# A change to a kernel

A Trainium2 kernel in Tile. Each change is traced through the code before it is run; then its result is given, and at the end why.

## The inputs

From the reference program:

~~~python
D_MODEL = 2048
BATCH = 1
SEQ = 256
DEPTH = 1
N_META = 16
CONV_CH = D_MODEL
CONV_WIDTH = 31
GLA_HEADS = 4
GLA_DK = D_MODEL // 2 // GLA_HEADS
GLA_DV = D_MODEL // GLA_HEADS
GLA_GATE_RANK = 16
GLA_TAU = 16.0
GLA_CHUNK = 64
PEER_HEADS = 8
PEER_NKEYS = 128
PEER_N = PEER_NKEYS * PEER_NKEYS
PEER_DK = 256
PEER_TOPK = 16
PEER_TOKEN_BLOCK = 128
EPS = 1e-6
COL_CONV = 2 * CONV_CH
COL_Q = GLA_HEADS * GLA_DK
COL_K = GLA_HEADS * GLA_DK
COL_V = GLA_HEADS * GLA_DV
COL_R = GLA_HEADS * GLA_DV
COL_A = GLA_GATE_RANK
COL_MERGE = 2 * D_MODEL
COL_TOTAL = COL_CONV + COL_Q + COL_K + COL_V + COL_R + COL_A + COL_MERGE
N_MEM = 256
N_MIXERS = 2
EXPAND = 2
INNER = EXPAND * D_MODEL
XA_HEADS = 4
XA_WIDTH = INNER // 4
XA_DIM = XA_WIDTH // XA_HEADS
MIX_WIDTH = INNER - XA_WIDTH
DN_HEAD_DIM = 128
DN_V_HEADS = MIX_WIDTH // DN_HEAD_DIM
DN_QK_HEADS = DN_V_HEADS // 2
DN_QK_WIDTH = DN_QK_HEADS * DN_HEAD_DIM
DN_CONV = 4
DN_CHUNK = 64
SB_HEAD_DIM = 128
SB_BLOCK = 128
def setup_inputs(seed=0):
    out = dict(first_inputs(seed))
    for name, value in second_inputs(seed + 1).items():
        if name != "x":
            out[name + "_2"] = value
    return out
def setup_inputs(seed=0):
    import zlib
    import numpy as np
    out = dict(_drawn_inputs(seed))
    spreads = {}
    factors = {'conv_ln_g': 2.966,
     'conv_ln_b': 3.087,
     'gla_norm_g': 3.449,
     'norm_g_2': 3.802,
     'mem_norm_g_2': 8.0,
     'xa_q_norm_g_2': 8.0,
     'xa_k_norm_g_2': 8.0,
     'dn_out_norm_g_2': 6.136}
    for name, (base, spread) in spreads.items():
        noise = np.random.default_rng([zlib.crc32(name.encode()), seed]).standard_normal(out[name].shape)
        drawn = base * np.exp(spread * noise) if base else spread * noise
        out[name] = __import__('jax').numpy.asarray(drawn.astype(out[name].dtype))
    for name, factor in factors.items():
        out[name] = (out[name] * factor).astype(out[name].dtype)
    return out
~~~

## The kernel

This version passes the check below. Parts that the changes do not touch are left out, as marked.

~~~python
import math
from collections import deque
from contextlib import ExitStack
import concourse.bass as bass
import concourse.tile as tile
from concourse import mybir
F32 = mybir.dt.float32
F32R = mybir.dt.float32r
I32 = mybir.dt.int32
U32 = mybir.dt.uint32
BF = mybir.dt.bfloat16
AF = mybir.ActivationFunctionType
OP = mybir.AluOpType
AX = mybir.AxisListType
PSUM = bass.MemoryType.PSUM
D = 2048
KT = D // 128
NT = 256
NM = 16
# ... lines 20 to 26 left out
class Background:
# ... lines 28 to 31 left out
    def add(self, gen, rate):
        self.work.append([gen, rate, 0.0])
        return self.work[-1]
    def tick(self, fine=False):
# ... lines 36 to 38 left out
        for w in list(self.work):
            w[2] += w[1] / 16.0 if fine else w[1]
            while w[2] >= 1.0:
                w[2] -= 1.0
                if next(w[0], StopIteration) is StopIteration:
# ... lines 44 to 46 left out
    def drain(self, item=None):
        self.busy = True
        for w in list(self.work):
            if item is None or w is item:
                for _ in w[0]:
                    pass
                self.work.remove(w)
        self.busy = False
def build(tc, I, out):
    nc = tc.nc
    V, S, T, G = nc.vector, nc.scalar, nc.tensor, nc.gpsimd
    ctx = ExitStack()
    with ctx:
        _build(tc, nc, V, S, T, G, ctx, I, out)
def _build(tc, nc, V, S, T, G, ctx, I, out):
    def pool(name, bufs=1, **kw):
        return tc.tile_pool(name=name, bufs=bufs, reuse_waits="tile", **kw)
    cst = ctx.enter_context(pool("cst"))
    hp = ctx.enter_context(pool("hp"))
    st = ctx.enter_context(pool("stream", bufs=2))
    sm = ctx.enter_context(pool("small", bufs=4))
    pxp = ctx.enter_context(ExitStack())
    xp = pxp.enter_context(pool("xp"))
    ps = ctx.enter_context(pool("ps", bufs=2, space=PSUM))
    def acc():
        return ps.tile([128, 512], F32, name="acc", tag="acc", bufs=4)
    def ptp():
        return ps.tile([128, 512], F32, name="tp", tag="tp", bufs=2)
    def pmm():
        return ps.tile([128, 512], F32, name="mm", tag="mm", bufs=2)
    bg = Background()
    HL = 4
    RW = 4
    HB = 10
# ... lines 81 to 96 stand in the diff
    tok = cst.tile([128, 2], F32, name="tok")
    iota_b = cst.tile([128, 128], BF, name="iota_b")
    ones = cst.tile([128, 128], F32, name="ones")
    lev0 = cst.tile([128, 128], F32, name="lev0")
    plv = ctx.enter_context(ExitStack())
    lev = plv.enter_context(pool("lev", side="right")).tile([128, 7, 128], F32, name="lev")
    prm = cst.tile([128, 128], F32, name="prm")
    half = cst.tile([128, 1], F32, name="half")
    xag = cst.tile([128, 5], F32, name="xag")
    with pool("setup") as su:
        jp = su.tile([128, 128], I32, name="jp")
        G.iota(jp, pattern=[[1, 128]], base=0, channel_multiplier=-1)
        col = su.tile([128, 128], I32, name="col")
        G.iota(col, pattern=[[1, 128]], base=0, channel_multiplier=0)
        row = su.tile([128, 128], I32, name="row")
        G.iota(row, pattern=[[0, 128]], base=0, channel_multiplier=1)
        V.tensor_scalar(ident, jp, 0.0, None, op0=OP.is_equal)
        V.tensor_scalar(triu, jp, 0.0, None, op0=OP.is_ge)
        upper = su.tile([128, 128], F32, name="upper")
        V.tensor_scalar(upper, jp, 0.0, None, op0=OP.is_gt)
        V.tensor_scalar(mneg, triu, 1.0, BIG, op0=OP.subtract, op1=OP.mult)
# ... lines 118 to 122 left out
        V.tensor_tensor(row, row, col, op=OP.bitwise_xor)
# ... lines 124 to 129 left out
        for n, a in enumerate((I["norm1_g"][0], I["conv_b"][0], I["conv_ln_g"][0], I["conv_ln_b"][0],
                               I["gla_norm_g"][0], I["norm_g_2"][0], I["mem_norm_g_2"], I["normf_g"])):
            nc.sync.dma_start(prows[n * 16:(n + 1) * 16, :], a.rearrange("(f p) -> f p", p=128))
        rows = su.tile([5, 128], F32, name="xrows")
        nc.gpsimd.dma_start(rows[0:2], I["xa_q_norm_g_2"].rearrange("o (f p) -> (o f) p", p=128))
        nc.gpsimd.dma_start(rows[2:4], I["xa_k_norm_g_2"].rearrange("o (f p) -> (o f) p", p=128))
        nc.gpsimd.dma_start(rows[4:5], I["dn_out_norm_g_2"])
        p = ptp()
        T.transpose(p[:, :128], prows, ident)
        V.tensor_copy(prm, p[:, :128])
        p = ptp()
        T.transpose(p[:, :5], rows, ident[:5, :5])
        V.tensor_copy(xag, p[:, :5])
        V.tensor_scalar(xag[:, 0:2], xag[:, 0:2], 1.0 / 16.0, None, op0=OP.mult)
    N1, CB, LG, LB, GN, NG, MG, FG = range(8)
    def pcol(v, f):
        return prm[:, v * 16 + f:v * 16 + f + 1]
    def split_store(hi, lo, src, scale=None):
        if scale is None:
            S.copy(hi, src)
            V.tensor_sub(lo, src, hi)
        else:
            S.activation(hi, src, AF.Copy, scale=scale)
            V.scalar_tensor_tensor(lo, src, scale, hi.bitcast(F32), op0=OP.mult, op1=OP.subtract)
    def load(src, shape):
        raw = st.tile([128] + shape, F32, name="raw", tag="raw", bufs=RW)
        if src is not None:
            nc.sync.dma_start(raw, src)
        return raw
    def split_tiles(shape):
        hi = st.tile([128] + shape, F32R, name="hi", tag="hi", bufs=HL)
        lo = st.tile([128] + shape, F32R, name="lo", tag="lo", bufs=HL)
        return hi, lo
    def stream(src, nk, n, tick=True):
        yield from halved(load(src, [nk, n]), nk, n, tick)
    def halved(raw, nk, n, tick=True):
        if tick:
            bg.tick()
        for f in range(2):
            hi, lo = split_tiles([nk // 2, n])
            split_store(hi, lo, raw[:, f * (nk // 2):(f + 1) * (nk // 2)])
            yield f * (nk // 2), hi, lo
    def mm3(o, lh, ll, rh, rl, start, stop):
        T.matmul(o, lhsT=lh, rhs=rh, start=start, stop=False)
        T.matmul(o, lhsT=lh, rhs=rl, start=False, stop=False)
        T.matmul(o, lhsT=ll, rhs=rh, start=False, stop=stop)
        if o.shape[-1] > 256:
            bg.tick(True)
        bg.tick(True)
    def proj_w(w, c0, xh, xl, nt, t0=0):
        a = [acc() for _ in range(2)]
        for kg in range(2):
            src = w[kg * 1024:(kg + 1) * 1024, c0:c0 + 256].rearrange("(k p) n -> p k n", p=128)
            for k0, hi, lo in stream(src, 8, 256):
                for f in range(2):
                    fs = slice(f * 128, (f + 1) * 128)
                    for kk in range(4):
                        k = kg * 8 + k0 + kk
# ... lines 188 to 198 stand in the diff
                        k = kg * 4 + k0 + kk
                        mm3(a[t], xh[:, k, ts], xl[:, k, ts], hi[:, kk], lo[:, kk], k == 0, k == nk - 1)
        return a
    def rsqrt(v, shape, wk=None):
        r = (wk or sm).tile(shape, F32, name="rs_r")
        u = (wk or sm).tile(shape, F32, name="rs_u")
        V.tensor_scalar(u.bitcast(I32), v.bitcast(I32), 1, None, op0=OP.logical_shift_right)
        V.tensor_scalar(r.bitcast(I32), u.bitcast(I32), -1.0, float(0x5F3759DF), op0=OP.mult, op1=OP.add)
        V.tensor_scalar(v, v, -0.5, None, op0=OP.mult)
        for _ in range(3):
            V.tensor_mul(u, r, r)
            V.tensor_mul(u, u, v)
            V.scalar_tensor_tensor(r, u, 1.5, r, op0=OP.add, op1=OP.mult)
        return r
    def rstd_of(ss, n, shape, wk=None):
        v = (wk or sm).tile(shape, F32, name="rs_v")
        V.tensor_scalar(v, ss, 1.0 / n, EPS, op0=OP.mult, op1=OP.add)
        return rsqrt(v, shape, wk)
    def square_sums(srcs, junk):
        ss = sm.tile([128, len(srcs)], F32, name="ssn")
        if any(n < 128 for _, n, _ in srcs):
            V.memset(ss, 1.0)
        for i, (x, n, _) in enumerate(srcs):
            S.activation(junk[:n], x, AF.Square, accum_out=ss[:n, i:i + 1])
        return ss
    def chunk(x, k):
        return x[:, k * 128:(k + 1) * 128]
    def norm_parts(buf, srcs, rs, gcol, xh, xl):
        bv = buf.rearrange("p (b t c) -> p b t c", b=2, t=2)
        def scale(q):
            for t, x in enumerate(srcs):
                S.activation(bv[:, q % 2, t], x[:, q * 512:(q + 1) * 512], AF.Copy, scale=rs[:, t:t + 1])
        scale(0)
        yield
        for k in range(KT):
            if k % 4 == 0 and k < 12:
                scale(k // 4 + 1)
            p = (ptp, pmm)[k % 2]()
            for t in range(2):
                T.transpose(p[:, t * 128:(t + 1) * 128], chunk(bv[:, k // 4 % 2, t], k % 4), ident)
            split_store(xh[:, k], xl[:, k], p[:, :NT], gcol(k))
            yield
    def along(wk, rs, toks, r=None):
        n = sum(n for _, n, _ in toks)
        if r is None:
            r = wk.tile([128, n], F32, name="rB", bufs=1)
        p = pmm()
        for i, (_, n, o) in enumerate(toks):
            dg = wk.tile([n, n], F32, name=f"dg{i}", bufs=1)
            V.tensor_scalar(dg, ident[:n, :n], rs[:n, i:i + 1], None, op0=OP.mult)
            T.matmul(p[:, o:o + n], lhsT=ones[:n], rhs=dg, start=True, stop=True)
        S.copy(r, p[:, :r.shape[1]])
        return r
    def heads_norm(wk, a, dst, scale):
        S.activation(dst, a, AF.Copy, scale=scale)
        q = wk.tile([128, 512], F32, name="hq", tag="hq")
        S.activation(q, dst, AF.Square)
        ss = sm.tile([128, 2], F32, name="ss2")
        V.tensor_reduce(ss, q.rearrange("p (h d) -> p h d", h=2), axis=AX.X, op=OP.add)
        r = rstd_of(ss, 256, [128, 2])
        for h2 in range(2):
            x = dst[:, h2 * 256:(h2 + 1) * 256]
            S.activation(x, x, AF.Copy, scale=r[:, h2:h2 + 1])
    def heads_T(src, dst, f0, g0):
        for f in range(4):
            p = ptp()
            for t in range(2):
                T.transpose(p[:, t * 128:(t + 1) * 128], src[t][:, f * 128:(f + 1) * 128], ident)
            S.activation(dst[:, f0 + f], p[:, :256], AF.Copy, scale=xag[:, g0 + f % 2:g0 + f % 2 + 1])
            yield
    def x_tiles(n=NT):
# ... lines 270 to 286 stand in the diff
    def zeros(x):
        z = cst.tile([128, 128], F32, name="zero", tag="zero", bufs=1)
        V.tensor_scalar(z.bitcast(I32), x.bitcast(I32), 0, None, op0=OP.bitwise_and)
        q = next(zq)
        nc.gpsimd.dma_start(table[:128 * 128 * NT].rearrange("(q p a b) o -> q p a (b o)", q=16, p=128, b=128)[q],
                            z[:, None, :].to_broadcast([128, 16, 128]))
        if q == 0:
            nc.gpsimd.dma_start(table[128 * 128 * NT:].rearrange("(p b) o -> p (b o)", p=2), z[:2])
    pgl = ctx.enter_context(ExitStack())
    gb = pgl.enter_context(pool("glb"))
    b = gb.tile([128, 8, NT], F32, name="b")
    bm = gb.tile([128, 8, NM], F32, name="bm")
    blast = gb.tile([128, 8, 2], F32, name="blast")
    eblast = gb.tile([128, 8], F32, name="eblast")
    it = 1.0 / 16.0
    pga = ctx.enter_context(ExitStack())
# ... lines 303 to 306 left out
    nc.sync.dma_start(wab[:16], I["w_alpha2"][0])
    nc.sync.dma_start(wab[16:17], I["b_alpha"])
    def log_decays():
        wah = ga.tile([128, KT, 16], F32R, name="wah")
        wal = ga.tile([128, KT, 16], F32R, name="wal")
        split_store(wah, wal, wa)
        p = pmm()
        for k in range(KT):
            mm3(p[:16, :NM + NT], wah[:, k], wal[:, k], xh[:, k], xl[:, k], k == 0, k == KT - 1)
        alow = ga.tile([17, NM + NT], F32, name="alow")
        V.memset(alow, 1.0)
        S.copy(alow[:16], p[:16, :NM + NT])
        yield
        la = [ga.tile([n, 1024], F32, name=f"la{n}_{o}") for n, o in ((NM, 0), (128, NM), (128, NM + 128))]
        for l, n, o in zip(la, (NM, 128, 128), (0, NM, NM + 128)):
            for c in range(2):
                cs = slice(c * 512, (c + 1) * 512)
                p = pmm()
# ... lines 325 to 327 left out
                S.activation(e, e, AF.Exp, scale=-1.0)
# ... lines 329 to 331 left out
        for c in range(2):
            for d in range(2):
                p = ptp()
# ... lines 335 to 339 left out
        p = ptp()
        for j in range(8):
            T.matmul(p[:, j * 16:(j + 1) * 16], lhsT=la[0][:, j * 128:(j + 1) * 128], rhs=triu[:NM, :NM],
                     start=True, stop=True)
        S.copy(bm, p[:, :128].rearrange("p (j t) -> p j t", j=8))
        V.tensor_scalar(blast[:, :, 0:1], bm[:, :, NM - 1:NM], it, None, op0=OP.mult)
# ... lines 346 to 349 left out
    pcw = ctx.enter_context(ExitStack())
    cw = pcw.enter_context(pool("cw", side="right")).tile([128, CW * 16], F32, name="cw")
    def conv_pools():
        s = ctx.enter_context(ExitStack())
        w = s.enter_context(pool("hgw", bufs=2, side="right"))
        return s, s.enter_context(pool("hg", side="right")), w
    def glu(hg, hgw, g, f0):
        th = []
        for a in proj_w(w_in, C_CONV + D + g * 256, xh, xl, NM + NT):
            x = hgw.tile([128, NM + NT], F32, name="th", bufs=2)
            S.activation(x, a, AF.Tanh, scale=0.5)
            th.append(x)
        for f, a in enumerate(proj_w(w_in, C_CONV + g * 256, xh, xl, NM + NT)):
            V.scalar_tensor_tensor(hg[:, 2 * g + f - f0, 14:], th[f], 1.0, a, op0=OP.add, op1=OP.mult)
    def taps(hg, f0, n):
        for f in range(f0, f0 + n):
            for j in range(CW):
                w = cw[:, j * 16 + f:j * 16 + f + 1]
                if j == 0:
                    V.tensor_scalar(ca[:, f], hg[:, f - f0, :NT], w, pcol(CB, f), op0=OP.mult, op1=OP.add)
# ... lines 370 to 374 left out
    hg = hgp.tile([128, FA, 14 + NM + NT], F32, name="hg")
    V.memset(hg[:, :, :14], 0.0)
    crows = I["conv_w"][0].rearrange("j (f p) -> (j f) p", p=128)
    p = ptp()
    for n in range(4):
        c = hgw.tile([124, 128], F32, name="crow")
        nc.gpsimd.dma_start(c, crows[n * 124:(n + 1) * 124])
        T.transpose(p[:, n * 124:(n + 1) * 124], c, ident[:124, :124])
    V.tensor_scalar(cw, p[:, :496], 0.5, None, op0=OP.mult)
    pot = phg.enter_context(pool("ot", side="right"))
    ot = pot.tile([128, KT, NT], F32, name="ot")
    bg.add(log_decays(), 1.2)
    for g in range(FA // 2):
        glu(hg, hgw, g, 0)
    bg.drain()
    pga.close()
    gp = pgl.enter_context(pool("gla"))
    gw = pgl.enter_context(pool("glaw", bufs=2))
    bg.add(taps(hg, 0, FA), 4.0)
    def gla_core(hd, kT, qT, vt, vm, rs):
        fd = slice(2 * hd, 2 * hd + 2)
        bb = b[:, fd]
        kk = kT[:, :, NM:]
        att = gp.tile([128, 2, 128], F32, name="att")
        p = pmm()
# ... lines 400 to 403 left out
        V.tensor_mul(att, p[:, :256].rearrange("p (c t) -> p c t", c=2),
                     ident[:, None, :].to_broadcast([128, 2, 128]))
        yield
        for lv in range(7):
# ... lines 408 to 420 left out
            S.activation(E, E, AF.Exp, scale=it)
# ... lines 422 to 424 left out
            p = pmm()
# ... lines 426 to 433 left out
        S.activation(qe, b[:, fd], AF.Exp, scale=it)
        V.tensor_mul(qe, qe, qT)
        kd = gp.tile([128, 2, NM + 128], F32, name="kd")
        for d in range(2):
            S.activation(kd[:, d, :NM], bm[:, 2 * hd + d], AF.Exp, scale=-it, bias=blast[:, 2 * hd + d, 0:1])
            S.activation(kd[:, d, NM:], b[:, 2 * hd + d, :128], AF.Exp, scale=-it, bias=blast[:, 2 * hd + d, 1:2])
        V.tensor_mul(kd, kd, kT[:, :, :NM + 128])
        yield
        kdm = gp.tile([NM, 256], F32, name="kdm")
        kd0 = gp.tile([128, 256], F32, name="kd0")
        for dst, n, o in ((kdm, NM, 0), (kd0, 128, NM)):
            p = ptp()
            for d in range(2):
                T.transpose(p[:n, d * 128:(d + 1) * 128], kd[:, d, o:o + n], ident)
# ... lines 448 to 450 left out
        for d in range(2):
            p = pmm()
# ... lines 453 to 455 left out
        for c in range(2):
            cs = slice(c * 128, (c + 1) * 128)
            po = ptp()
# ... lines 459 to 462 left out
            if c == 0:
                for d in range(2):
                    p = pmm()
                    T.matmul(p, lhsT=kd0[:, d * 128:(d + 1) * 128], rhs=vt[:, 0], start=True, stop=True)
                    V.scalar_tensor_tensor(St[:, d], St[:, d], eblast[:, 2 * hd + d:2 * hd + d + 1], p,
                                           op0=OP.mult, op1=OP.add)
                yield
            ss = sm.tile([128, 1], F32, name="ss")
            sq = gw.tile([128, 2, NT], F32, name="E")
            S.activation(sq.rearrange("p d t -> p (d t)"), po, AF.Square, accum_out=ss)
            r = rstd_of(ss, 512, [128, 1])
            V.scalar_tensor_tensor(rs[:, c], po, r, rs[:, c], op0=OP.mult, op1=OP.mult)
# ... lines 475 to 484 left out
    for hd in range(GH):
# ... lines 486 to 491 left out
        rs = gw.tile([128, 2, 512], F32, name="rs")
# ... lines 493 to 498 left out
        if core is not None:
            bg.drain(core)
# ... lines 501 to 508 left out
    bg.drain()
# ... lines 510 to 570 left out
    for cb in range(4):
# ... lines 572 to 581 left out
    bg.drain()
# ... lines 583 to 589 left out
    for cb in range(4):
        for t, a in enumerate(proj_a(w_in, 0, KT, C_G + cb * 512, xh, xl, NM)):
            S.activation(g1[:, t, cb * 512:(cb + 1) * 512], a, AF.Tanh, scale=0.5)
        zeros(g1[:, 0, cb * 512:cb * 512 + 128])
    bg.drain()
    pn2 = ctx.enter_context(ExitStack())
    n2 = pn2.enter_context(pool("norm2", side="right"))
    n2g = n2.tile([128, KT], F32, name="n2g")
    nc.gpsimd.dma_start(n2g, I["norm2_g"])
    ss4 = n2.tile([128, 2, 4], F32, name="ss4")
    mth = xp.tile([128, KT, NT], F32R, name="mth", tag="xh")
    mtl = xp.tile([128, KT, NT], F32R, name="mtl", tag="xl")
    with pool("ycw", bufs=2) as yw:
        for cb in range(4):
            cs = slice(cb * 512, (cb + 1) * 512)
            for t, a in enumerate(proj_a(I["w_conv_out"][0], 0, KT, cb * 512, ych, ycl)):
# ... lines 606 to 609 left out
            for k in range(cb * 4, cb * 4 + 4):
                p = ptp()
                for t in range(2):
                    T.transpose(p[:, t * 128:(t + 1) * 128], m[:, t, k * 128:(k + 1) * 128], ident)
                split_store(mth[:, k], mtl[:, k], p[:, :NT], half)
    pg1.close()
    pyc.close()
    hT = pn2.enter_context(pool("hT", side="right")).tile([128, KT, NT], F32, name="hT")
    for cb in range(4):
        cs = slice(cb * 512, (cb + 1) * 512)
        for t, a in enumerate(proj_a(I["w_out"][0], 0, KT, cb * 512, mth, mtl)):
            V.tensor_add(h[:, t, cs], h[:, t, cs], a)
            S.activation(n2.tile([128, 512], BF, name="junk", bufs=1), h[:, t, cs], AF.Square,
                         accum_out=ss4[:, t, cb:cb + 1])
        zeros(h[:, 0, cb * 512:cb * 512 + 128])
        for k in range(cb * 4, cb * 4 + 4):
            p = ptp()
            for t in range(2):
                T.transpose(p[:, t * 128:(t + 1) * 128], chunk(h[:, t], k), ident)
            S.activation(hT[:, k], p[:, :NT], AF.Copy, scale=n2g[:, k:k + 1])
    pmx.close()
    pxp.close()
    xp = ctx.enter_context(pool("xq"))
    xh, xl = x_tiles()
    for k in range(KT):
        split_store(xh[:, k], xl[:, k], hT[:, k])
    ss = n2.tile([128, 2], F32, name="ssq")
    V.tensor_reduce(ss, ss4, axis=AX.X, op=OP.add)
    rs2 = cst.tile([128, 2], F32, name="rs2")
    V.tensor_copy(rs2, rstd_of(ss, D, [128, 2]))
    rB2 = cst.tile([128, NT], F32, name="rB2")
    along(n2, rs2, [(None, 128, 0), (None, 128, 128)], rB2)
    pn2.close()
    pcw.close()
    plv.close()
    Vv = I["peer_v"][0]
    hid = tc.dram_tile([128 * 128, NT], F32, name="hid")
    ids = {}
    def fetch(dst, rows, ids):
        G.indirect_dma_start(out=dst, out_offset=None, in_=rows,
                             in_offset=bass.IndirectOffsetOnAxis(ap=ids.bitcast(U32), axis=0))
    mark = {}
    def hidden(e2):
        a = pmm()
        for e in range(2):
            for k0, hi, lo in stream(I["peer_u"][e2 * 2 + e], KT, 128, False):
                for kk in range(8):
                    k = k0 + kk
                    mm3(a[:, e * NT:(e + 1) * NT], hi[:, kk], lo[:, kk], xh[:, k], xl[:, k],
# ... lines 659 to 662 left out
        mark["V"] = V.tensor_tensor(g, a.rearrange("p (e t) -> p e t", e=2), rB2[:, None, :].to_broadcast([128, 2, NT]), op=OP.mult)
# ... lines 664 to 666 left out
    pix = ctx.enter_context(ExitStack())
    ixp = pix.enter_context(pool("ix"))
    ptk = ctx.enter_context(ExitStack())
    tkp = ptk.enter_context(pool("tk"))
    before = []
    def top16(vals, idx, src, work):
        V.max(vals[:, 0:8], src)
        V.max_index(idx[:, 0:8], vals[:, 0:8], src)
        V.match_replace(work, in_to_replace=vals[:, 0:8], in_values=src, imm_value=-3.0e38)
        V.max(vals[:, 8:16], work)
        V.max_index(idx[:, 8:16], vals[:, 8:16], work)
    def choose_head(hd, sc, ts):
# ... lines 679 to 707 left out
        for n, k in enumerate((4, 2)):
# ... lines 709 to 720 left out
        V.tensor_reduce(sg, ge, axis=AX.X, op=OP.add)
# ... lines 722 to 730 left out
        V.tensor_reduce(ii, eq, axis=AX.X, op=OP.add)
# ... lines 732 to 738 left out
        for i, t in enumerate(ts):
            for s in range(16):
                d = G.indirect_dma_start(
                    out=table, out_offset=bass.IndirectOffsetOnAxis(ap=idx[:, i, s:s + 1].bitcast(U32), axis=0),
                    in_=gts[:, i, s:s + 1], in_offset=None, compute_op=OP.add)
                for hd0, t0, d0 in before:
                    if hd0 == hd or t0 != t:
                        tc.declare_no_dep(d.ins, d0.ins, reason="other tokens, or other experts of a head")
                before.append((hd, t, d))
        yield
        for i in range(0, ns, 8):
# ... lines 750 to 753 left out
            ohs.append(oh)
# ... lines 755 to 758 left out
    def count_some():
        if not steps:
            steps.append(ptp())
        oh = ohs.popleft()
        for s in range(8):
            T.matmul(steps[0][:, :128], lhsT=oh[:, 1, s], rhs=oh[:, 0, s], start=len(steps) == 1, stop=len(steps) == 256)
            steps.append(s)
    def choose():
        age = 0
        for hd in range(8):
            while hd >= len(scs):
                yield
            for ts in ([0], [1]) if hd == 0 else ([0, 1],):
                for _ in choose_head(hd, scs[hd], ts):
                    yield
                    age = age + 1 if ohs else 0
                    if age > OL:
                        count_some()
                        age = OL
        while ohs:
            yield
# ... lines 780 to 803 stand in the diff
        raw = st.tile([128, 8, 2, 128], F32, name="raw", tag="raw", bufs=RW)
        nc.sync.dma_start(raw[:, :, 0], I["peer_k1"][0].rearrange("h n d -> n h d"))
        nc.sync.dma_start(raw[:, :, 1], I["peer_k2"][0].rearrange("h n d -> n h d"))
        rk = raw.rearrange("p h c d -> p (h c) d")
        for g in range(4):
            p = ptp()
            for j in range(4):
                T.transpose(p[:, j * 128:(j + 1) * 128], rk[:, g * 4 + j], ident)
            S.copy(kT[:, g * 4:g * 4 + 4], p.rearrange("p (j n) -> p j n", j=4))
        def scores(g, qT):
            p = pmm()
            for t in range(2):
                for j in range(2):
                    T.matmul(p[:, (t * 2 + j) * 128:(t * 2 + j + 1) * 128], lhsT=qT[:, j, t * 128:(t + 1) * 128],
                             rhs=kT[:, 2 * g + j], start=True, stop=True)
            sc = tkp.tile([128, 2, 2, 128], F32, name="sc", bufs=8)
            for t in range(2):
                S.activation(sc[:, t], p[:, t * 256:(t + 1) * 256].rearrange("p (j n) -> p j n", j=2), AF.Copy,
                             scale=rs2[:, t:t + 1])
            scs.append(sc)
            if g == 0:
                bg.add(choose(), CH)
        late = None
        for g in range(8):
            qT = pq.tile([128, 2, NT], F32, name="pqT", bufs=3)
            for f, a in enumerate(proj_w(I["peer_wq"][0], g * 256, xh, xl, NT)):
                S.copy(qT[:, f], a)
            if late is not None:
# ... lines 832 to 834 left out
    def compact(cnt):
        lists = [tc.dram_tile([257 * 128, 1], F32, name=f"lists{i}") for i in range(2)]
# ... lines 837 to 849 left out
        V.scalar_tensor_tensor(rank, rank, 2.0, late, op0=OP.mult, op1=OP.add)
# ... lines 851 to 856 left out
        V.tensor_scalar(both, far, 0.5, 0.25, op0=OP.subtract, op1=OP.mult)
# ... lines 858 to 862 left out
        keys = [tkp.tile([128, NR], F32, name=f"keys{i}", bufs=1) for i in range(2)]
        used = keys[1]
        V.tensor_scalar(used, cnt, 0.5, None, op0=OP.is_gt)
        cn = tkp.tile([128, 2], F32, name="cn", bufs=1)
        V.tensor_reduce(cn[:, 0:1], used, axis=AX.X, op=OP.add)
        V.tensor_mul(keys[0], used, evf[:, 0])
        own = tkp.tile([128, NR], F32, name="own", bufs=1)
        yield
        for r in range(NR // 8):
            r8 = slice(r * 8, r * 8 + 8)
            V.max(own[:, r8], keys[r % 2])
            if r < NR // 8 - 1:
                V.match_replace(keys[1 - r % 2], in_to_replace=own[:, r8], in_values=keys[r % 2], imm_value=0.0)
            if r % 4 == 3:
                yield
        p = pmm()
# ... lines 879 to 891 left out
        for x in range(2):
            G.indirect_dma_start(
                out=lists[x].rearrange("(p b) o -> p (b o)", b=128),
                out_offset=bass.IndirectOffsetOnAxis(ap=to[x].bitcast(U32), axis=1), in_=own, in_offset=None)
        yield
        yield
        p = pmm()
# ... lines 899 to 924 left out
    def weigh(e2, wp, ww, natural=False):
        wh = wp.tile([128, 2, NT], F32R, name="wh")
        wl = wp.tile([128, 2, NT], F32R, name="wl")
# ... lines 928 to 939 left out
        split_store(wh, wl, hq)
        return wh, wl
    def v_rows(e2, hf):
        raw = load(None, [2, 1024])
        for e in range(2):
            k = e2 * 2 + e
            fetch(raw[:, e], Vv.rearrange("e (h f) -> (e h) f", h=2), ids["v"][:, hf, k:k + 1])
        return raw
    def v_row(k):
        raw = load(None, [2, 1024])
        fetch(raw.rearrange("p h f -> p (h f)"), Vv, ids["h"][:, k:k + 1])
        return raw
    def add_row(a, e, w, hi, lo, start, stop):
        wh, wl = w
        for t in range(2):
            ts = slice(t * 128, (t + 1) * 128)
            for c in range(2):
                cs = slice(c * 512, (c + 1) * 512)
                mm3(a[t][c], wh[:, e, ts], wl[:, e, ts], hi[:, 0, cs], lo[:, 0, cs], start, stop)
    def take_values(a, hf):
        for t in range(2):
            for c in range(2):
                cs = slice(hf * 1024 + c * 512, hf * 1024 + (c + 1) * 512)
                V.tensor_add(h[:, t, cs], h[:, t, cs], a[t][c])
    def norm3(hf):
        parts = [(t, c, slice(c * 512, (c + 1) * 512)) for c in range(hf * 2, hf * 2 + 2) for t in range(2)]
        def squares(i):
            for t, c, cs in parts:
                S.activation(ptp(), h[:, t, cs], AF.Square, accum_out=ss3[:, i, t, c:c + 1])
        squares(0)
        for k in range(hf * 8, hf * 8 + 8):
            p = (ptp, pmm)[k % 2]()
            for t in range(2):
                T.transpose(p[:, t * 128:(t + 1) * 128], chunk(h[:, t], k), ident)
            split_store(xh2[:, k], xl2[:, k], p[:, :NT], ng3[:, k:k + 1])
            yield
        g = I["normf_g"]
        for t, c, cs in parts:
            if t == 0:
                nfb = n3.tile([128, 512], F32, name="nfb", bufs=1)
                nc.sync.dma_start(nfb, bass.AP(tensor=g.tensor, offset=g.offset + c * 512, ap=[[0, 128], [1, 512]]))
            V.tensor_mul(h[:, t, cs], h[:, t, cs], nfb)
        squares(1)
        yield
    pge = ctx.enter_context(ExitStack())
    gel = pge.enter_context(pool("gel", bufs=4))
    MEM, IX = 30, 55
    for e2 in range(NR // 2):
# ... lines 988 to 996 stand in the diff
        if e2 == IX:
            bg.drain()
            index_rows()
    bg.drain()
# ... lines 1001 to 1009 stand in the diff
            for hf in range(2):
                a = [[acc() for _ in range(2)] for _ in range(2)]
                rows = Vv.rearrange("(i p) f -> p i f", p=128)[:, e2 * 2:e2 * 2 + 2, hf * 1024:hf * 1024 + 1024]
                for e, hi, lo in halved(load(rows, [2, 1024]), 2, 1024):
# ... lines 1014 to 1035 stand in the diff
    for e2 in range(NP - LP):
        for e in range(2):
            for hf, hi, lo in halved(v_row(e2 * 2 + e), 2, 1024):
                add_row(a[hf], e, ws[e2], hi, lo, e2 == 0 and e == 0, False)
            if e == 0 and e2 + WA < NP:
                ws.append(weigh(e2 + WA, wp, ww))
    while len(ws) < NP:
        ws.append(weigh(len(ws), wp, ww))
    pww.close()
    pmk = ctx.enter_context(ExitStack())
    mkp = pmk.enter_context(pool("mk", side="right"))
    km = mkp.tile([128, 8, 256], F32, name="km")
    vm2 = mkp.tile([128, 2, 1024], F32, name="vm2")
    nc.sync.dma_start(km, kmd)
    nc.sync.dma_start(vm2, vmd)
    pn3 = ctx.enter_context(ExitStack())
    n3 = pn3.enter_context(pool("norm3", side="right"))
    ng3 = n3.tile([128, KT], F32, name="ng3")
    V.tensor_mul(ng3, prm[:, FG * 16:FG * 16 + 16], prm[:, NG * 16:NG * 16 + 16])
    xh2, xl2 = x_tiles()
    ss3 = n3.tile([128, 2, 2, 4], F32, name="ss3")
    for hf in range(2):
        if hf == 1:
            bg.add(norm3(0), 1.0)
        for e2 in range(NP - LP, NP):
            for e, hi, lo in halved(v_rows(e2, hf), 2, 1024):
                add_row(a[hf], e, ws[e2], hi, lo, False, e2 == NP - 1 and e == 1)
        take_values(a[hf], hf)
    bg.drain()
    pwt.close()
    pix.close()
    w2 = I["dn_w_in_2"][0]
    pxa = ctx.enter_context(ExitStack())
    xap = pxa.enter_context(pool("xa"))
    oxa = xap.tile([128, 2, 1024], F32, name="oxa")
    bg.fine = True
    def queries(wk, cb, qs):
        for t, (a, q) in enumerate(zip(proj_a(w2, 0, KT, Z_XQ + cb * 512, xh, xl), qs)):
            heads_norm(wk, a, q, rq[:, 1, t:t + 1])
    xh, xl = xh2, xl2
    pd = ctx.enter_context(ExitStack())
# ... lines 1077 to 1079 left out
    V.tensor_copy(og, xag[:, 4:5])
# ... lines 1081 to 1084 left out
    gcd = tc.dram_tile([VH, 2, 128], F32, name="gcd")
    rbd = tc.dram_tile([6, 8, 128], F32, name="rbd")
# ... lines 1087 to 1089 left out
    def later(n, work):
        for _ in range(n):
            yield
        yield from work
    def rates():
        ss = n3.tile([128, 2, 2], F32, name="ss3s")
        V.tensor_reduce(ss, ss3, axis=AX.X, op=OP.add)
        v = n3.tile([128, 2, 2], F32, name="rv")
        V.tensor_scalar(v[:, 0], ss[:, 0], 1.0 / D, EPS, op0=OP.mult, op1=OP.add)
        V.tensor_scalar(v[:, 1], v[:, 0], EPS, None, op0=OP.mult)
        V.scalar_tensor_tensor(v[:, 1], ss[:, 1], 1.0 / D, v[:, 1], op0=OP.mult, op1=OP.add)
        V.tensor_copy(rq, rsqrt(v, [128, 2, 2]))
        for _ in range(28):
            yield
        along(n3, rq[:, 1], [(None, 128, 0), (None, 128, 128)], rB3)
# ... lines 1105 to 1107 left out
    def decays(ds_):
        rws = I["dn_conv_w_2"][0].rearrange("j (f p) -> (j f) p", p=128)
        rows = []
        for n in range(2):
            rows.append(ds_.tile([96, 128], F32, name="drow"))
            nc.gpsimd.dma_start(rows[n], rws[n * 96:(n + 1) * 96])
        al = ds_.tile([128, 2, VH], F32, name="al", bufs=1)
        for n, a in enumerate((I["dn_a_log_2"], I["dn_dt_bias_2"])):
            nc.gpsimd.dma_start(al[:, n], bass.AP(tensor=a.tensor, offset=a.offset, ap=[[0, 128], [1, VH]]))
        wab = load(w2[:, Z_AB:Z_AB + 48].rearrange("(k p) n -> p k n", p=128), [KT, 48])
        yield
        wh, wl = split_tiles([KT, 48])
        split_store(wh, wl, wab)
# ... lines 1121 to 1130 left out
        p = ptp()
        for n in range(2):
            T.transpose(p[:, n * 96:(n + 1) * 96], rows[n], ident[:96, :96])
        V.tensor_copy(dcw, p[:, :192])
        yield
        p = pmm()
        for k in range(KT):
            mm3(p[:48, :NT], wh[:, k], wl[:, k], xh[:, k], xl[:, k], k == 0, k == KT - 1)
# ... lines 1139 to 1143 left out
        for t in range(2):
            p = ptp()
            T.transpose(p[:, :48], ab[:, t * 128:(t + 1) * 128], ident[:48, :48])
# ... lines 1147 to 1150 left out
            S.activation(e, e, AF.Exp, scale=-1.0)
# ... lines 1152 to 1155 left out
            gs.append(g)
            V.tensor_scalar(beta[:, t], p[:, VH:48], rq[:, 1, t:t + 1], None, op0=OP.mult)
            S.activation(beta[:, t], beta[:, t], AF.Tanh, scale=0.5)
            V.tensor_scalar(beta[:, t], beta[:, t], 0.5, 0.5, op0=OP.mult, op1=OP.add)
            yield
        for _ in range(6):
            yield
        for t in range(2):
            p = ptp()
# ... lines 1165 to 1169 left out
        p = ptp()
# ... lines 1171 to 1175 left out
    def attend(wk, qm, cb, qs):
        yield from heads_T(qs, qm, 0, 0)
        es, sums = [], []
        for t in range(2):
            p = pmm()
            for hd in range(2):
                for d in range(2):
                    T.matmul(p[:, hd * 256:(hd + 1) * 256], lhsT=qm[:, hd * 2 + d, t * 128:(t + 1) * 128],
                             rhs=km[:, (cb * 2 + hd) * 2 + d], start=(d == 0), stop=(d == 1))
            mx = sm.tile([128, 2], F32, name="mx")
            V.tensor_reduce(mx, p.rearrange("p (h m) -> p h m", h=2), axis=AX.X, op=OP.max)
            V.tensor_scalar(mx, mx, -1.0, None, op0=OP.mult)
            e = wk.tile([128, 512], F32, name="e")
            sm_ = sm.tile([128, 2], F32, name="sums")
            for hd in range(2):
                hs = slice(hd * 256, (hd + 1) * 256)
                S.activation(e[:, hs], p[:, hs], AF.Exp, bias=mx[:, hd:hd + 1], accum_out=sm_[:, hd:hd + 1])
            V.reciprocal(sm_, sm_)
            es.append(e)
            sums.append(sm_)
            yield
        yield
        for t in range(2):
            pe = ptp()
            for hd in range(2):
                for mt_ in range(2):
                    T.transpose(pe[:, (hd * 2 + mt_) * 128:(hd * 2 + mt_ + 1) * 128],
                                es[t][:, hd * 256 + mt_ * 128:hd * 256 + (mt_ + 1) * 128], ident)
            eT = wk.tile([128, 4, 128], F32, name="eT", bufs=1)
# ... lines 1205 to 1207 left out
            po = pmm()
            for hd in range(2):
                for mt_ in range(2):
                    T.matmul(po[:, hd * 256:(hd + 1) * 256], lhsT=eT[:, hd * 2 + mt_],
                             rhs=vm2[:, mt_, (cb * 2 + hd) * 256:(cb * 2 + hd + 1) * 256],
                             start=(mt_ == 0), stop=(mt_ == 1))
            V.tensor_tensor(oxa[:, t, cb * 512:(cb + 1) * 512].rearrange("p (h d) -> p h d", h=2),
# ... lines 1215 to 1218 left out
    w_o2 = I["w_out_2"][0]
# ... lines 1220 to 1235 left out
    class Group:
        pass
    def prepare(g, q):
# ... lines 1239 to 1244 left out
        p = pmm()
        for t in range(2):
            for j in range(4):
                sq = gp1.tile([128, 128], F32, name="sqn", bufs=1)
                S.activation(sq, q.kq[:, j // 2, j % 2, t * 128:(t + 1) * 128], AF.Square)
# ... lines 1250 to 1264 left out
        q.be = gp1.tile([128, 4], F32, name="be")
# ... lines 1266 to 1276 left out
    def delta(g, q, vT):
# ... lines 1278 to 1285 left out
        for t in range(2):
# ... lines 1287 to 1291 left out
            for j in range(4):
                S.activation(bv[:, j], p[:, j * 128:(j + 1) * 128], AF.Copy,
                             scale=beta[:, t, g * 4 + j:g * 4 + j + 1])
# ... lines 1295 to 1411 left out
        ks = tmp()
# ... lines 1413 to 1426 left out
    def wrap_up(q, zs):
        for t in range(2):
# ... lines 1429 to 1431 left out
            ss = gp2.tile([128, 4], F32, name="ss4")
# ... lines 1433 to 1458 left out
        for c, c0 in ((0, 1536), (1, 0)):
# ... lines 1460 to 1465 left out
    def values(g):
        vT = gp1.tile([128, 4, NT], F32, name="vT2", bufs=1)
        for v2 in range(2):
            c0 = 3072 + g * 512 + v2 * 256
# ... lines 1470 to 1482 left out
        for cb in range(4):
# ... lines 1484 to 1494 left out
        for _ in put_y([oxa[:, t, (g - 6) * 512:(g - 5) * 512] for t in range(2)], *y, None):
            pass
        return y
    with ExitStack() as pqt:
        wk = pqt.enter_context(pool("attq", bufs=2))
        qs = [[wk.tile([128, 512], F32, name=f"qn{cb}{t}", bufs=1) for t in range(2)] for cb in range(2)]
        qm = wk.tile([128, 4, 256], F32, name="qm", bufs=1)
        with pool("dset", bufs=2, side="right") as ds_:
# ... lines 1503 to 1507 left out
            bg.drain()
        pn3.close()
        wk = pqt.enter_context(pool("att", bufs=2))
        att = bg.add(attend(wk, qm, 0, qs[0]), 3.3)
        kq = keys_queries(0)
        bg.drain(att)
        bg.add(attend(wk, qm, 1, qs[1]), 3.3)
        vT = values(0)
        bg.drain()
# ... lines 1517 to 1519 left out
    for g in range(6):
# ... lines 1521 to 1538 left out
        else:
            bg.drain(end)
            project_out(g - 1, *y)
        if g < 5:
            bg.drain()
# ... lines 1544 to 1547 left out
    bg.drain(main)
    bg.add(wrap_up(q, zs), 1.5)
    project_out(7, *y)
    bg.drain()
    y = y_tiles()
    for _ in y_out(q, y):
# ... lines 1554 to 1560 left out
def kernel(**inputs):
# ... lines 1562 to 1579 left out
    for i, (shape, dtype) in enumerate(_OUTS):
        dt = _mybir.dt.from_np(_np.dtype(dtype))
        outs.append(nc.dram_tensor(f"out_{i}_dram", shape, dt, kind="ExternalOutput").ap())
# ... lines 1583 to 1586 left out
~~~

## The check

Each version is built for the chip and then run in the instruction-level simulator with its race detector on. The run must end, and the outputs must be finite and agree with the reference within bounds. A version can fail by a data race, a semaphore race, a deadlock, NaN or inf, wrong values, a read of memory that it has not written, or a refusal by the build. The simulator fills memory that was never written with NaN and refuses most reads of bytes that still belong to an earlier tile. Tile gives a tile its slot at its first write; tiles of one tag take their slots in the order in which the code first writes them, while other ready work may be reordered; a deadlock over slots is found when the kernel is built.

## Change 1, to the kernel above

~~~diff
--- before.py
+++ after.py
@@ -81,16 +81,13 @@
     CH = 1.4
     BG = 9
     NS = 106
-    WA, LP = 5, 6
+    WA, LP = 4, 6
     NR = 128
     OB, OL = 4, 3
+    h = hp.tile([128, 2, D], F32, name="h")
     pn1 = ctx.enter_context(ExitStack())
     nw1 = pn1.enter_context(pool("norm1"))
     meta = nw1.tile([NM, D], F32, name="meta", bufs=1)
-    nc.sync.dma_start(meta, I["meta_tokens"])
-    h = hp.tile([128, 2, D], F32, name="h")
-    for t in range(2):
-        nc.sync.dma_start(h[:, t], I["x"][0, t * 128:(t + 1) * 128, :])
     ident = cst.tile([128, 128], F32, name="ident")
     triu = cst.tile([128, 128], F32, name="triu")
     mneg = cst.tile([128, 128], F32, name="mneg")
@@ -188,11 +185,11 @@
                         mm3(a[f][:, :nt], hi[:, kk, fs], lo[:, kk, fs], xh[:, k, t0:t0 + nt], xl[:, k, t0:t0 + nt],
                             k == 0, k == KT - 1)
         return [x[:, :nt] for x in a]
-    def proj_a(w, r0, nk, c0, xh, xl, t0=0):
+    def proj_a(w, r0, nk, c0, xh, xl, t0=0, begun=None):
         a = [acc() for _ in range(2)]
         for kg in range(nk // 4):
             src = w[r0 + kg * 512:r0 + (kg + 1) * 512, c0:c0 + 512].rearrange("(k p) n -> p k n", p=128)
-            for k0, hi, lo in stream(src, 4, 512):
+            for k0, hi, lo in begun if begun and kg == 0 else stream(src, 4, 512):
                 for t in range(2):
                     ts = slice(t0 + t * 128, t0 + (t + 1) * 128)
                     for kk in range(2):
@@ -270,17 +267,77 @@
         a = xp.tile([128, KT, n], F32R, name="xh", tag="xh")
         b = xp.tile([128, KT, n], F32R, name="xl", tag="xl")
         return a, b
+    kmd = tc.dram_tile([128, 8, 256], F32, name="kmd")
+    vmd = tc.dram_tile([128, 2, 1024], F32, name="vmd")
+    def mem_tiles():
+        return [me.tile([128, KT, NT], F32R, name=n) for n in ("mh", "ml")] + [me.tile([128, 2], F32, name="mr")]
+    def memory(hook=None):
+        ss = me.tile([128, 2, 4], F32, name="ssq")
+        for hf in range(2):
+            raw = load(I["mem_T"][:, hf * 8:hf * 8 + 8], [8, NT])
+            if hook is not None:
+                hook(hf)
+            for k in range(8):
+                split_store(mh[:, hf * 8 + k], ml[:, hf * 8 + k], raw[:, k], pcol(MG, hf * 8 + k))
+                yield
+        for t in range(2):
+            x = load(I["mem_2"][0, t * 128:(t + 1) * 128, :], [D])
+            for q in range(4):
+                S.activation(acc(), x[:, q * 512:(q + 1) * 512], AF.Square, accum_out=ss[:, t, q:q + 1])
+            yield
+        s1 = me.tile([128, 2], F32, name="ssr")
+        V.tensor_reduce(s1, ss, axis=AX.X, op=OP.add)
+        V.tensor_copy(mr, rstd_of(s1, D, [128, 2]))
+        yield
+    wkv = I["mem_w_kv_2"][0]
     w_in = I["w_in"][0]
     xh, xl = x_tiles(NM + NT)
     toks = [(meta, NM, 0), (h[:, 0], 128, NM), (h[:, 1], 128, NM + 128)]
-    rB = along(nw1, rstd_of(square_sums(toks, nw1.tile([128, D], F32, name="junk")), D, [128, 3]), toks)
-    for k in range(KT):
-        p = (acc, ptp, acc, pmm)[k % 4]()
-        for x, n, o in toks:
-            T.transpose(p[:, o:o + n], chunk(x, k), ident[:n, :n])
-        xs = nw1.tile([128, NM + NT], F32, name="xs", bufs=3)
-        V.tensor_mul(xs, p[:, :NM + NT], rB)
-        split_store(xh[:, k], xl[:, k], xs, pcol(N1, k))
+    def norm1():
+        rs = rstd_of(square_sums(toks, nw1.tile([128, D], F32, name="junk")), D, [128, 3])
+        yield
+        rB = along(nw1, rs, toks)
+        yield
+        for k in range(KT):
+            p = (ptp, pmm)[k % 2]()
+            for x, n, o in toks:
+                T.transpose(p[:, o:o + n], chunk(x, k), ident[:n, :n])
+            xs = nw1.tile([128, NM + NT], F32, name="xs", bufs=3)
+            V.tensor_mul(xs, p[:, :NM + NT], rB)
+            split_store(xh[:, k], xl[:, k], xs, pcol(N1, k))
+            yield
+    def first_loads(hf):
+        if hf == 0:
+            return
+        nc.sync.dma_start(meta, I["meta_tokens"])
+        for t in range(2):
+            nc.sync.dma_start(h[:, t], I["x"][0, t * 128:(t + 1) * 128, :])
+    def mem_keys(wk, cb, mh, ml, mr, begun=None):
+        ks = []
+        for t, a in enumerate(proj_a(wkv, 0, KT, cb * 512, mh, ml, begun=begun)):
+            ks.append(wk.tile([128, 512], F32, name="kn", bufs=2))
+            heads_norm(wk, a, ks[-1], mr[:, t:t + 1])
+        yield
+        km = wk.tile([128, 4, 256], F32, name="kms")
+        for _ in heads_T(ks, km, 0, 2):
+            pass
+        nc.scalar.dma_start(kmd[:, cb * 4:cb * 4 + 4], km)
+    with pool("mem0", side="right") as me, pool("kvw0", side="right") as kvw:
+        mh, ml, mr = mem_tiles()
+        for _ in memory(first_loads):
+            pass
+        bg.add(norm1(), 1.6)
+        keys = mem_keys(kvw, 1, mh, ml, mr)
+        next(keys)
+        for cb in range(2):
+            for t, a in enumerate(proj_a(wkv, 0, KT, 1024 + cb * 512, mh, ml)):
+                vm2 = kvw.tile([128, 512], F32, name="vn", bufs=2)
+                S.activation(vm2, a, AF.Copy, scale=mr[:, t:t + 1])
+                nc.scalar.dma_start(vmd[:, t, cb * 512:(cb + 1) * 512], vm2)
+            if cb == 0:
+                for _ in keys:
+                    pass
+        bg.drain()
     pn1.close()
     table = tc.dram_tile([(128 * 128 + 1) * NT, 1], F32, name="table")
     zq = iter(range(16))
@@ -780,24 +837,6 @@
             count_some()
         yield
         yield from compact(steps[0][:, :128])
-    kmd = tc.dram_tile([128, 8, 256], F32, name="kmd")
-    vmd = tc.dram_tile([128, 2, 1024], F32, name="vmd")
-    def memory():
-        ss = me.tile([128, 2, 4], F32, name="ssq")
-        for hf in range(2):
-            raw = load(I["mem_T"][:, hf * 8:hf * 8 + 8], [8, NT])
-            for k in range(8):
-                split_store(mh[:, hf * 8 + k], ml[:, hf * 8 + k], raw[:, k], pcol(MG, hf * 8 + k))
-                yield
-        for t in range(2):
-            x = load(I["mem_2"][0, t * 128:(t + 1) * 128, :], [D])
-            for q in range(4):
-                S.activation(acc(), x[:, q * 512:(q + 1) * 512], AF.Square, accum_out=ss[:, t, q:q + 1])
-            yield
-        s1 = me.tile([128, 2], F32, name="ssr")
-        V.tensor_reduce(s1, ss, axis=AX.X, op=OP.add)
-        V.tensor_copy(mr, rstd_of(s1, D, [128, 2]))
-        yield
     ctx.enter_context(tc.manual_schedule(engines={mybir.EngineType.PE}))
     with pool("pq") as pq:
         kT = pq.tile([128, 16, 128], F32, name="pkT")
@@ -988,9 +1027,7 @@
         if e2 == MEM:
             pme = ctx.enter_context(ExitStack())
             me = pme.enter_context(pool("mem", side="right"))
-            mh = me.tile([128, KT, NT], F32R, name="mh")
-            ml = me.tile([128, KT, NT], F32R, name="ml")
-            mr = me.tile([128, 2], F32, name="mr")
+            mh, ml, mr = mem_tiles()
             bg.add(memory(), 0.75)
         for _ in hidden(e2):
             bg.tick()
@@ -1001,9 +1038,17 @@
     pge.close()
     ptk.close()
     pwt = ctx.enter_context(ExitStack())
-    wp = pwt.enter_context(pool("wt", bufs=7))
+    wp = pwt.enter_context(pool("wt", bufs=5))
     pww = pwt.enter_context(ExitStack())
     ww = pww.enter_context(pool("wtw", bufs=2))
+    pbe = ctx.enter_context(ExitStack())
+    be = pbe.enter_context(pool("begun", side="right"))
+    raw = load(wkv[0:512, 0:512].rearrange("(k p) n -> p k n", p=128), [4, 512])
+    begun = []
+    for f in range(2):
+        hi, lo = (be.tile([128, 2, 512], F32R, name=f"{n}{f}") for n in ("bh", "bl"))
+        split_store(hi, lo, raw[:, f * 2:f * 2 + 2])
+        begun.append((f * 2, hi, lo))
     with tc.If(nc.values_load(ids["n"][0:1, 0:1]) > NS * 128):
         for e2 in range(NR // 2):
             w = weigh(e2, wp, ww, True)
@@ -1014,22 +1059,10 @@
                     add_row(a, e, w, hi, lo, e == 0, e == 1)
                 take_values(a, hf)
     ws = [weigh(e2, wp, ww) for e2 in range(WA)]
-    wkv = I["mem_w_kv_2"][0]
     with pool("kvw", side="right") as kvw:
-        ks = []
-        for cb in range(2):
-            for t, a in enumerate(proj_a(wkv, 0, KT, cb * 512, mh, ml)):
-                ks.append(kvw.tile([128, 512], F32, name="kn", bufs=4))
-                heads_norm(kvw, a, ks[-1], mr[:, t:t + 1])
-        for cb in range(2):
-            for t, a in enumerate(proj_a(wkv, 0, KT, 1024 + cb * 512, mh, ml)):
-                vm2 = kvw.tile([128, 512], F32, name="vn")
-                S.activation(vm2, a, AF.Copy, scale=mr[:, t:t + 1])
-                nc.scalar.dma_start(vmd[:, t, cb * 512:(cb + 1) * 512], vm2)
-            km = kvw.tile([128, 4, 256], F32, name="kms")
-            for _ in heads_T(ks[cb * 2:cb * 2 + 2], km, 0, 2):
-                pass
-            nc.scalar.dma_start(kmd[:, cb * 4:cb * 4 + 4], km)
+        for _ in mem_keys(kvw, 0, mh, ml, mr, begun):
+            pass
+    pbe.close()
     pme.close()
     a = [[[ptp() for _ in range(2)], [pmm() for _ in range(2)]], [[acc() for _ in range(2)] for _ in range(2)]]
     NP = NS // 2
~~~

### Trace

**Step 1. The hunks in order.**
- Constants: `WA` goes from 5 to 4, while `LP` stays 6 and `NS` stays 106. `h` is allocated before `norm1`, and the loads of `meta` and `x` leave this place.
- `proj_a` gains `begun`, which replaces the stream for `kg == 0`.
- The `kmd`/`vmd` DRAM tiles, `mem_tiles` and `memory(hook)` move to the front. `norm1` becomes a background generator. `mem_keys` is new. A first memory pass in pools `mem0`/`kvw0` (right side) writes all of `vmd` and `kmd[:, 4:8]`.
- The old `memory` is removed, and the `MEM` branch calls `mem_tiles()`.
- Pool `wt` goes from `bufs=7` to `bufs=5`. Pool `begun` (right) holds four tiles `bh0, bl0, bh1, bl1`, each [128,2,512].
- The late K/V work shrinks to `mem_keys(kvw, 0, ..., begun)`.

**Step 2. Are `meta` and `h` written before they are read?** `memory(first_loads)` calls `hook(0)`, which returns, then `hook(1)`, which issues the three loads. That generator is exhausted before `bg.add(norm1(), 1.6)`, so `square_sums(toks, ...)` follows the DMAs in code order and Tile adds the waits. `mh, ml, mr` are assigned before `memory` first runs. `prm`, read by `pcol(MG, ...)`, is filled in the setup block above. Order and names hold.

**Step 3. Does `norm1` finish before `xh` is used, and can it disturb PSUM tiles?** Each trip takes one tile from `(ptp, pmm)[k % 2]`, transposes into columns 0:272, reads it by `V.tensor_mul`, and only then yields. No PSUM tile is held over a yield. `proj_a` accumulates in `acc`, a different tag, and two live tiles never share a bank. `heads_T` also takes and consumes each `ptp` between yields. `bg.drain()` ends the `with` block, before `pn1.close()` and before any `glu`. This closes.

**Step 4. Is all of `kmd` and `vmd` written?** The first pass uses `mem_keys(kvw, 1, ...)`, so columns 4:8 of `kmd`, and the `cb` loop writes `vmd` for t = 0, 1 and both 512-column halves. The late pass writes `kmd[:, 0:4]`. The reads `nc.sync.dma_start(km, kmd)` and `nc.sync.dma_start(vm2, vmd)` come later and see complete tensors. In the first pass `ks` holds two `kn` tiles with `bufs=2`; both survive until `for _ in keys`. Nothing is missing.

**Step 5. Does `begun` match what the stream would give?** The raw tile covers rows 0:512 and columns 0:512 of `wkv`. The entries are `(0, hi, lo)` and `(2, hi, lo)`, with k = 0..3 for `kg = 0`. The call has `cb = 0`, so `c0 = 0`. `kg = 1..3` stream as usual. `start` at k = 0 and `stop` at k = 15 stay. The four tiles have distinct names and one slot each, so they do not recycle. The values agree.

**Step 6. Pool nesting and space.** On the right, `lev` is below `mem0` and `kvw0`, which close in reverse order. Later `mem`, `begun`, `kvw` close as `kvw`, `pbe`, `pme`. At the late place, `wt` falls by 8 KiB (two tags of 2 KiB, two slots fewer), `begun` adds 16 KiB, and `kvw` loses about 6 KiB; the growth is about 2 KiB. The total cannot be formed, since many lines are left out.

**Step 7. Does `wt` with five slots carry the weights in the main loop?** `weigh` takes `wh` and `wl` from `wp`, each [128,2,NT], with the pool's default, now 5. `NP = NS // 2 = 53`.
- Before the loop: `ws[0..3]`.
- Trip e2 = 0: at e == 0, `add_row` uses `ws[0]`, then `ws[4]` is made. That is five live tiles, 0..4, in five slots.
- Trip e2 = 1: `ws[5]` takes the slot of `ws[0]`, whose last reader was in trip 0. This works.
- Middle trip e2 = 23: `ws[27]` takes the slot of `ws[22]`, finished in trip 22.
- Last trip, e2 = NP - LP - 1 = 46: `ws[50]` takes the slot of `ws[45]`.

In the steady loop WA + 1 = 5 slots suffice.

**Step 8. And after the loop?** The list has 4 + 47 = 51 entries. Then `while len(ws) < NP: ws.append(weigh(len(ws), wp, ww))` makes `ws[51]` and `ws[52]`.
- `ws[51]` takes the slot of `ws[46]`, whose last use was in trip 46. It is free.
- `ws[52]` takes the slot of `ws[47]`. The loop stopped at e2 = 46, so `ws[47]` has not been used at all.

The readers of `ws[47]` are in `for e2 in range(NP - LP, NP)`, that is 47..52, under `for hf in range(2)`: `add_row(a[hf], e, ws[e2], ...)`. The tail therefore needs `ws[47]` to `ws[52]`, six weights, all live until the `hf = 1` pass. Before the change seven slots covered six.

**Step 9. Can reordering rescue it?** The slot is granted at the first write of `ws[52]`, and it is released only after every reader of `ws[47]`, including the `hf = 1` matmuls. The engine order of PE is fixed by `tc.manual_schedule(engines={mybir.EngineType.PE})`, entered before this region. On PE, the `hf = 0` matmuls for e2 = 52 come before the `hf = 1` matmuls for e2 = 47. So `ws[52]` waits for the `hf = 1` use of `ws[47]`, and that use waits behind the `hf = 0` use of `ws[52]`. The `hf = 0`, e2 = 52 matmuls need `ws[52]` written. The cycle closes. Both `wh` and `wl` show it.

**Step 10. Does the `tc.If` branch alter the count?** It calls `weigh(e2, wp, ww, True)` too, but those tiles are finished inside the block; they only shift which physical slot comes first. A distance of five tiles remains between `ws[47]` and `ws[52]`.

**Step 11. Weighing.** The front move, `begun` and the DRAM tiles trace clean. The slot cycle is certain on every schedule: six weights must coexist and the `wt` pool offers five per tag. A space refusal is only possible, with about 2 KiB of growth. The forecast is a deadlock over slots, found while the kernel is built, at the first write of `ws[52]`.

Verdict before the run: it deadlocks (chance of passing: 3 in 100).

### Result

The version deadlocked.

~~~text
DeadlockException: Deadlock detected!
Tile nfb_32092 (needed by I-32093, InstDMACopy from kernel.py::1019) is waiting for a slot of tag 'nfb' (without tag= or offset=, a tile's tag is its name) of pool 'norm3' (bufs=1); all of that tag's slots are held by nfb_32088.
Tile wh_31529 (needed by I-31546, InstTensorCopy from kernel.py::146) is waiting for a slot of tag 'wh' (without tag= or offset=, a tile's tag is its name) of pool 'wt' (bufs=5); all of that tag's slots are held by wh_31182, wh_31273, wh_31364, wh_31455, wh_31510.
Tile hi_31866 (needed by I-31868, InstTensorCopy from kernel.py::146) is waiting for a slot of tag 'hi' (without tag= or offset=, a tile's tag is its name) of pool 'stream' (bufs=4); all of that tag's slots are held by hi_31766, hi_31782, hi_31822, hi_31838.
Tile raw_32030 (needed by I-32033, InstDMACopy from kernel.py::706) is waiting for a slot of tag 'raw' (without tag= or offset=, a tile's tag is its name) of pool 'stream' (bufs=4); all of that tag's slots are held by raw_31854, raw_31898, raw_31942, raw_31986.
If the tiles on a line above must be live at the same time, raise bufs= for their tag or give some of them another tag.
  line 1616, in kernel: with _tile.TileContext(nc, schedule_with_timeline_sim=True) as tc:
~~~

## Trying a fix

Steps 8 and 9 found this fault. `wh_31529` is `ws[52]`, waiting for `wt` (`bufs=5`) while `ws[47]` to `ws[51]` hold it. The `hi`, `raw` and `nfb` lines are likely knock-on waits. `LP = 6` demands six weights; `LP = 5` fits five slots without the 4 KiB of a sixth.

~~~diff
--- before.py
+++ after.py
@@ -82,5 +82,5 @@
     BG = 9
     NS = 106
-    WA, LP = 4, 6
+    WA, LP = 4, 5
     NR = 128
     OB, OL = 4, 3
~~~

The first loop now ends at e2 = 47, so `ws[52]` takes the slot of `ws[47]` after its last reader, and the tail keeps only `ws[47 + 1]` to `ws[52]`, five weights in five slots. The summation order stays. No space is added. Risks are a left-out use of `LP` and a second fault behind this deadlock; both weigh less than the closed count. Chance of passing: 85 in 100.

The patched version passed the check.

The run confirms that five slots carry the tail once it keeps five weights, and that no second fault stood behind the deadlock for this check; the patched version was not run on a chip. The patch cures the fault. It keeps `WA = 4` and `bufs=5`, and gives up one of six trips in the `hf == 1` pass, over which `norm3(0)` is spread. Raising `wt` to `bufs=6` would close the count too, but needs room for the 4 KiB of a sixth slot.

## Why change 1 failed

The deciding rule is that a slot is free only after the last reader of its tile; it comes from Tile and from the message. The tail reads its weights once per `hf`, so all `LP` of them must be live together, whatever `WA` is. Before the change the tail was just as long, and `bufs=7` protected it with one slot to spare.

On a chip. The build stops while the instructions are being ordered, so no program exists and nothing reaches a chip.

The trace in hindsight. Step 8 decided it and step 9 closed the cycle; step 7's count for the steady loop also holds.

Step 11's "with about 2 KiB of growth" covers the late place only, as step 6 counted it. The new front pools hold `mh` and `ml` at 16 KiB each, plus `kvw0` at about 14 KiB (`kn` 4, `hq` 2, `kms` 4, `vn` 4), none of it summed. The patched version, with the same pools, passed, so it fits.

Step 9 states as fact that `tc.manual_schedule` fixes the order on PE, and step 11's "certain on every schedule" rests on it. The printed code does not define that call; the reported deadlock agrees with the reading. Step 10's remark on slots inside the `If` is also unproven.

To carry over. When a change lowers a pool's `bufs` or a prefetch depth, count the tiles still live in the loop's tail as well as in its steady state, above all where a later pass rereads the same tiles.
